# A change to a kernel

A Trainium2 kernel in Tile. Each change is traced through the code before it is run; then its result is given, and at the end why.

## The inputs

From the reference program:

~~~python
D_MODEL = 1024
BATCH = 1
SEQ = 4096
DEPTH = 1
CTX_LEN = 256
GRID_W = 64
D_HGRN = 512
HGRN_HEADS = 4
HGRN_HEAD_DIM = D_HGRN // HGRN_HEADS
HGRN_CHUNK = 64
D_CONV = 512
CONV_WIDTH = 31
D_MIX = D_HGRN + D_CONV
SPLITS = [D_HGRN, 2 * D_HGRN, 3 * D_HGRN, 4 * D_HGRN, 5 * D_HGRN,
          5 * D_HGRN + D_CONV, 5 * D_HGRN + 2 * D_CONV]
D_IN = 5 * D_HGRN + 3 * D_CONV
EPS = 1e-6
kernel_name = "hymba_hgrn2_conformer_dit_block"
_first_inputs = setup_inputs
_narrow_inputs = setup_inputs
_drawn_inputs = setup_inputs
def setup_inputs(seed: int = 0) -> dict:
    key = jax.random.key(seed)
    ks = jax.random.split(key, 20)
    nrm = jax.random.normal
    f32 = jnp.float32
    return {
        "x": nrm(ks[0], (BATCH, SEQ, D_MODEL), f32),
        "c": nrm(ks[1], (BATCH, D_MODEL), f32),
        "ctx": nrm(ks[2], (BATCH, CTX_LEN, D_MODEL), f32),
        "c_ctx": nrm(ks[3], (D_MODEL,), f32),
        "norm_g": 1.0 + 0.02 * nrm(ks[4], (DEPTH, D_MODEL), f32),
        "w_mod": 0.5 * D_MODEL ** -0.5 * nrm(ks[5], (DEPTH, D_MODEL, 3 * D_MODEL), f32),
        "b_mod": 0.02 * nrm(ks[6], (DEPTH, 3 * D_MODEL), f32),
        "w_in": D_MODEL ** -0.5 * nrm(ks[7], (DEPTH, D_MODEL, D_IN), f32),
        "lb_logits": 0.5 * nrm(ks[8], (DEPTH + 1, 2, D_HGRN), f32),
        "hgrn_norm_g": 1.0 + 0.02 * nrm(ks[9], (DEPTH, D_HGRN), f32),
        "conv_w": CONV_WIDTH ** -0.5 * nrm(ks[10], (DEPTH, CONV_WIDTH, D_CONV), f32),
        "conv_b": 0.02 * nrm(ks[11], (DEPTH, D_CONV), f32),
        "conv_ln_g": 1.0 + 0.02 * nrm(ks[12], (DEPTH, D_CONV), f32),
        "conv_ln_b": 0.02 * nrm(ks[13], (DEPTH, D_CONV), f32),
        "w_out": D_MIX ** -0.5 * nrm(ks[14], (DEPTH, D_MIX, D_MODEL), f32),
        "final_norm_g": 1.0 + 0.02 * nrm(ks[15], (D_MODEL,), f32),
    }
def setup_inputs(seed=0):
    import zlib
    import numpy as np
    out = dict(_first_inputs(seed))
    spreads = {}
    factors = {'ctx': 8.0,
     'c_ctx': 8.0,
     'norm_g': 8.0,
     'b_mod': 3.95,
     'hgrn_norm_g': 28.505,
     'conv_b': 24.531,
     'conv_ln_g': 40.192,
     'conv_ln_b': 39.072,
     'final_norm_g': 8.283}
    for name, (base, spread) in spreads.items():
        noise = np.random.default_rng([zlib.crc32(name.encode()), seed]).standard_normal(out[name].shape)
        drawn = base * np.exp(spread * noise) if base else spread * noise
        out[name] = __import__('jax').numpy.asarray(drawn.astype(out[name].dtype))
    for name, factor in factors.items():
        out[name] = (out[name] * factor).astype(out[name].dtype)
    return out
def setup_inputs(seed=0):
    out = dict(_narrow_inputs(seed))
    wider = {'hgrn_norm_g': 4.59, 'conv_ln_g': 4.67, 'conv_ln_b': 4.64, 'final_norm_g': 3.25}
    for name, times in wider.items():
        mean = out[name].mean()
        out[name] = (mean + times * (out[name] - mean)).astype(out[name].dtype)
    return out
def setup_inputs(seed=0):
    import zlib
    import numpy as np
    out = dict(_drawn_inputs(seed))
    spreads = {}
    factors = {}
    for name, (base, spread) in spreads.items():
        noise = np.random.default_rng([zlib.crc32(name.encode()), seed]).standard_normal(out[name].shape)
        drawn = base * np.exp(spread * noise) if base else spread * noise
        out[name] = __import__('jax').numpy.asarray(drawn.astype(out[name].dtype))
    for name, factor in factors.items():
        out[name] = (out[name] * factor).astype(out[name].dtype)
    return out
~~~

## The kernel

This version passes the check below. Parts that the changes do not touch are left out, as marked.

~~~python
from contextlib import ExitStack
import concourse.bass as bass
from concourse import mybir
from concourse._compat import with_exitstack
from concourse.masks import make_identity
F16 = mybir.dt.float16
BF16 = mybir.dt.bfloat16
F32 = mybir.dt.float32
F32R = mybir.dt.float32r
I32 = mybir.dt.int32
U8 = mybir.dt.uint8
AF = mybir.ActivationFunctionType
ALU = mybir.AluOpType
AX = mybir.AxisListType
PSUM = bass.MemoryType.PSUM
DRAM = bass.MemoryType.DRAM
P = 128
D = 1024
KC = D // P
T = 4096
TB = 256
NB = T // TB
CTX = 256
NH = 4
GW = 64
TAPS = 31
HALF = TAPS // 2
H = P // 2
EPS = 1e-6
LEVELS = (1, 2, 4, 8, 16, 32)
PASSES = ((0, 0), (1, 0), (0, 1))
G_Q, G_ZF, G_ZB, G_V, G_GA, G_U, G_UG, G_GB = range(8)
R_C, R_CC = 0, 8
R_NG, R_BM, R_LB, R_HG, R_CB, R_LG, R_LBI = 0, 8, 32, 48, 52, 56, 60
NROW = 64
def merge(*gens):
    runs = []
    for n, g in gens:
        runs.append([0, n, g])
    while runs:
        r = min(runs, key=lambda r: r[0] / r[1])
        try:
            next(r[2])
            r[0] += 1
        except StopIteration:
            runs.remove(r)
def chain(*gs):
    for g in gs:
        yield from g
def part(g, n):
    for _ in range(n):
        next(g)
        yield
def idle(n):
    for _ in range(n):
        yield
def rsqrt(nc, pool, out, v, n, tag, eng=None):
    eng = eng or nc.gpsimd
    y, t, h = out, pool.tile([P, n], F32, tag=tag + "t", name=tag + "t"), v
    nc.vector.tensor_scalar(y.bitcast(I32), v.bitcast(I32), -0.5, float(0x5F3759DF), ALU.mult, ALU.add)
    if n == 1:
        h = pool.tile([P, n], F32, tag=tag + "h", name=tag + "h")
        eng.tensor_scalar(h, v, -0.5, 0.0, ALU.mult, ALU.add)
    for _ in range(3):
# ... lines 65 to 67 left out
        else:
# ... lines 69 to 71 left out
            eng.tensor_tensor(y, y, t, ALU.mult)
def fap(t, off, dims):
    return bass.AP(t.tensor, t.offset + off, [list(t.ap[0])] + [list(d) for d in dims])
@with_exitstack
# ... lines 76 to 78 left out
):
# ... lines 80 to 82 left out
    cp = ctx.enter_context(tc.tile_pool(name="cp", bufs=1))
    sm = ctx.enter_context(tc.tile_pool(name="sm", bufs=2))
    dr = ctx.enter_context(tc.tile_pool(name="dr", bufs=1, space=DRAM))
    ps_pr = ctx.enter_context(tc.tile_pool(name="ps_pr", bufs=2, space=PSUM))
    ps_tr = ctx.enter_context(tc.tile_pool(name="ps_tr", bufs=2, space=PSUM))
    ps_lv = ctx.enter_context(tc.tile_pool(name="ps_lv", bufs=2, space=PSUM))
    ps_o = ctx.enter_context(tc.tile_pool(name="ps_o", bufs=2, space=PSUM))
    def const(shape, dt=F32, name=None):
        return cp.tile(shape, dt, tag=name, name=name)
    ident = const([P, P], name="ident")
# ... lines 93 to 97 left out
    s_b = const([P, NH, P], name="s_b")
    fb_all = const([P, T // P, NH], name="fb_all")
    lbv = const([P, 2, NH], name="lbv")
    oml = const([P, 2, NH], name="oml")
    gv = const([P, 2, KC], name="gv")
    shv = const([P, 2, KC], name="shv")
    ra = const([P, 2], name="ra")
    es = const([P, 2, 8], name="es")
    aTd = [dr.tile([P, 2, KC, TB], F16, tag=f"aTd{b}", name=f"aTd{b}") for b in range(NB)]
    opd = [dr.tile([P, NH * P], F32, tag=f"opd{g}", name=f"opd{g}") for g in range(T // P)]
    qbd = [dr.tile([P, NH * P], F32, tag=f"qbd{g}", name=f"qbd{g}") for g in range(T // P)]
    ubd = [dr.tile([P, NH * P], F32, tag=f"ubd{g}", name=f"ubd{g}") for g in range(T // P)]
    yrd = [dr.tile([P, 2, TB], F32, tag=f"yrd{b}", name=f"yrd{b}") for b in range(NB)]
    gud = [dr.tile([P, 2, TB], F32, tag=f"gud{b}", name=f"gud{b}") for b in range(NB)]
    gtd = dr.tile([P, D], F32, tag="gtd", name="gtd")
    gsd = dr.tile([2, D], F32, tag="gsd", name="gsd")
    w2d = {g: [dr.tile([P, 2, 2 * 512], F16, tag=f"w2d{g}_{i}", name=f"w2d{g}_{i}") for i in range(4)] for g in (G_GA, G_GB)}
    wod = [[dr.tile([P, KC, 512], F32, tag=f"wod{i}_{n}", name=f"wod{i}_{n}") for n in range(2)] for i in range(2)]
    def exponent(out_s, out_r, ssq):
        e = sm.tile([P, 2], F32, tag="expo", name="expo")[:, 0 : ssq.shape[1]]
        nc.vector.tensor_scalar(e, ssq, 2.0 ** -80, None, ALU.max)
        ei = e.bitcast(I32)
        nc.vector.tensor_scalar(ei, ei, 24, 23, ALU.logical_shift_right, ALU.logical_shift_left)
        nc.vector.tensor_scalar(out_r, e, 2.0 ** 64, None, ALU.mult)
        nc.vector.reciprocal(out_s, out_r)
        nc.vector.tensor_scalar(out_s, out_s, 2.0 ** 14, None, ALU.mult)
    sc2 = const([P, KC, 2], name="sc2")
    rwall = const([P, 8, 2], name="rwall")
    def group_scale(ssq, g):
        with tc.high_priority():
            tot = sm.tile([P, 1], F32, tag="tot", name="tot")
            nc.vector.tensor_reduce(tot, ssq, AX.X, ALU.add)
            pb = ps_lv.tile([P, 512], F32, tag="lv", name="pb")
            nc.tensor.matmul(pb[:, 0:1], ones, tot, start=True, stop=True)
            rw = rwall[:, g, :]
            tot2 = sm.tile([P, 1], F32, tag="tot2", name="tot2")
            nc.vector.tensor_copy(tot2, pb[:, 0:1])
            exponent(rw[:, 0:1], rw[:, 1:2], tot2)
    def evac_scale(g):
        for i in range(2):
            nc.vector.tensor_scalar(es[:, i, g : g + 1], rwall[:, g, 1:2], ra[:, i : i + 1], 2.0 ** -28, ALU.mult, ALU.mult)
    def split_chunk(hi, lo, st, g, dve=False):
        rw = rwall[:, g, 0:1]
        if dve:
            nc.vector.tensor_scalar(hi, st, rw, None, ALU.mult)
        else:
            nc.scalar.activation(hi, st, AF.Copy, scale=rw)
        nc.vector.scalar_tensor_tensor(lo, st, rw, hi, ALU.mult, ALU.subtract)
    def win_rows(g, k, n):
        return w_in[k * P : (k + n) * P, 512 * g : 512 * g + 512].rearrange("(k p) n -> p k n", p=P)
    wp = ctx.enter_context(tc.tile_pool(name="wp", bufs=1))
    e1 = ctx.enter_context(tc.tile_pool(name="e1", bufs=1))
    with ExitStack() as s1:
        W = {g: wp.tile([P, 2, KC, 512], F16, tag=f"w{g}", name=f"w{g}") for g in (G_ZF, G_V, G_U, G_UG)}
        pair = wp.tile([P, 2, 2, KC, 512], F16, tag="pair", name="pair")
        W[G_ZB], W[G_Q] = pair[:, 0], pair[:, 1]
        m1 = s1.enter_context(tc.tile_pool(name="m1", bufs=1))
        marks = {"sig": []}
        def after(ins):
            return tc.issue_after(ins.ins)
        def prep(src, r0, which, aT, spread=False):
            xt, ssq = [], sm.tile([P, 2], F32, tag="xssq", name="xssq")
            for i in range(2):
                t = e1.tile([P, D], F32, tag="xt", name="xt", bufs=2)
                nc.sync.dma_start(t, src[r0 + i * P : r0 + (i + 1) * P, :])
                xt.append(t)
            for i in range(2):
                junk = e1.tile([P, D], BF16, tag="A", name="junk")
                nc.scalar.activation(junk, xt[i], AF.Square, accum_out=ssq[:, i : i + 1])
            yield
            r = sm.tile([P, 2], F32, tag="xr", name="xr")
# ... lines 169 to 173 left out
            for hf in range(2):
                if spread and hf:
                    A = e1.tile([P, 4, TB], F32, tag="f", name="A2", bufs=2)
                else:
                    A = e1.tile([P, 4, TB], F32, tag="A", name="A")
                for k2 in range(2):
                    if spread and hf:
                        ps = ps_o.tile([P, 2, TB], F32, tag="o", name="ps_x")
                    else:
                        ps = ps_tr.tile([P, 2, TB], F32, tag="tr", name="ps_x")
# ... lines 184 to 194 left out
                marks["aT"] = nc.vector.tensor_tensor(aT[:, 1, sl, :], A, aT[:, 0, sl, :], ALU.subtract)
                yield
        N_PREP = 8
        def prep_rows(r0, aT):
            for i in range(2):
                t = e1.tile([P, D], F32, tag="xt", name="xt", bufs=2)
                hl = e1.tile([P, 2, D], F16, tag="A", name="hl")
                nc.sync.dma_start(t, x[r0 + i * P : r0 + (i + 1) * P, :])
                yield
                ssq = sm.tile([P, 1], F32, tag="xssq", name="xssq")
                nc.scalar.activation(hl[:, 0, :].bitcast(BF16), t, AF.Square, accum_out=ssq)
                nc.vector.tensor_scalar(ssq, ssq, 1.0 / D, EPS, ALU.mult, ALU.add)
                r = sm.tile([P, 1], F32, tag="xr", name="xr")
# ... lines 208 to 220 left out
        N_ROWS = 16
        def new_aT():
            return e1.tile([P, 2, KC, TB], F16, tag="aT", name="aT", bufs=2)
        def proj_cm(ps, w, aT, ct):
            for j in range(2):
                n = 0
                for wi, ai in PASSES:
                    for k in range(KC):
                        nc.tensor.matmul(ps[:, j, :], w[:, wi, k, (ct + j) * P : (ct + j + 1) * P], aT[:, ai, k, :],
                                         start=n == 0, stop=n == 23)
                        n += 1
                if j == 0:
                    yield
        def proj_v(which, aT, vt, i):
            pv = ps_pr.tile([P, 512], F32, tag="pr", name="pv")
            n = 0
            for wi, ai in PASSES:
                for k in range(KC):
                    nc.tensor.matmul(pv, aT[:, ai, k, i * P : (i + 1) * P], W[G_V][:, wi, k, :], start=n == 0, stop=n == 23)
                    n += 1
                    if n == 12:
                        yield
            nc.scalar.activation(vt, pv, AF.Copy, scale=es[:, which, G_V : G_V + 1])
            yield
        def proj_f(which, aT, fts):
            for d, g in ((0, G_ZF), (1, G_ZB)):
                for ct in (0, 2):
                    ps = ps_pr.tile([P, 2, TB], F32, tag="pr", name="ps_z")
                    yield from proj_cm(ps, W[g], aT, ct)
                    for gi in range(2):
                        ins = nc.scalar.activation(fts[gi][:, d, ct : ct + 2, :], ps[:, :, gi * P : (gi + 1) * P],
                                                   AF.Sigmoid, scale=es[:, which, g : g + 1])
                    marks["sig"].append(ins)
                    for gi in range(2):
                        for j in range(2):
                            fa = fts[gi][:, d, ct + j, :]
                            if gi:
                                nc.scalar.activation(fa, fa, AF.Identity, scale=oml[:, d, ct + j : ct + j + 1],
                                                     bias=lbv[:, d, ct + j : ct + j + 1])
                            else:
                                nc.vector.tensor_scalar(fa, fa, oml[:, d, ct + j : ct + j + 1], lbv[:, d, ct + j : ct + j + 1],
                                                        ALU.mult, ALU.add)
                    yield
        masks = m1.tile([P, len(LEVELS), H], U8, name="masks")
        s_f = m1.tile([P, NH, P], F32, name="s_f")
        S = 512
        def raw(g):
            return W[g].rearrange("p a k n -> p (a k n)").bitcast(F32).rearrange("p (k n) -> p k n", n=512)
        def new_X():
            return m1.tile([P, 4, S], F32, tag="X", name="X", bufs=2)
        def small_tiles():
            res = []
            for pool, tag, n, bufs in ((m1, "km", 3, 3), (e1, "gu0", 1, 1), (e1, "gu1", 1, 1), (e1, "gu2", 1, 1), (m1, "SC", 1, 1), (m1, "SD", 1, 1)):
                for _ in range(n):
                    res.append(pool.tile([P, 1, 512], F32, tag=tag, name="raw", bufs=bufs))
            return res
        def load_w(g, parts, k=0):
            for t in parts:
                n = t.shape[1]
                nc.sync.dma_start(t, win_rows(g, k, n))
                k += n
        def halves(t, n=4):
            return [t[:, i : i + n, :] for i in range(0, t.shape[1], n)]
        def scale_w(g, parts):
            ssq = sm.tile([P, 8], F32, tag="ssq", name="ssq")
            k = 0
            for i, t in enumerate(parts):
                n = t.shape[1]
                nc.scalar.activation(W[g].bitcast(BF16)[:, 0, k : k + n, :], t, AF.Square, accum_out=ssq[:, i : i + 1])
                k += n
            group_scale(ssq[:, 0 : len(parts)], g)
        def split_w(g, parts):
            k = 0
            for t in parts:
                n = t.shape[1]
                split_chunk(W[g][:, 0, k : k + n, :], W[g][:, 1, k : k + n, :], t, g, dve=k % 4 == 2)
                k += n
                yield
        rows = m1.tile([NROW, P], F32, tag="sg", name="rows")
        cols = m1.tile([16, P], F32, tag="KT", name="cols")
        cwr = m1.tile([TAPS, 512], F32, tag="yr", name="cwr")
        for r0, src in ((R_C, c[0]), (R_CC, c_ctx)):
            nc.sync.dma_start(cols[r0 : r0 + 8, :], src.rearrange("(r p) -> r p", p=P))
        MOD = (2, 3, 0, 1)
        mod_st = {2: halves(raw(G_UG)), 3: halves(raw(G_U)), 0: halves(raw(G_Q)), 1: [new_X(), new_X()]}
        def load_mod(j, n):
            for i in range(0, KC, n):
                nc.sync.dma_start(mod_st[j][i // 4][:, i % 4 : i % 4 + n, :],
                                  w_mod[i * P : (i + n) * P, 512 * j : 512 * j + 512].rearrange("(k p) n -> p k n", p=P))
# ... lines 310 to 324 left out
        pv1 = ps_lv.tile([P, 512], F32, tag="lv", name="pv1")
# ... lines 326 to 331 left out
        pv0 = ps_lv.tile([P, 512], F32, tag="lv", name="pv0")
# ... lines 333 to 338 left out
        pc0 = ps_lv.tile([P, 512], F32, tag="lv", name="pc0")
# ... lines 340 to 343 left out
        for j in MOD:
# ... lines 345 to 348 left out
            pm = ps_pr.tile([P, 512], F32, tag="pr", name="pm")
            for k in range(KC):
                nc.tensor.matmul(pm[0:2, :], sc2[:, k, :], mod_st[j][k // 4][:, k % 4, :], start=k == 0, stop=k == KC - 1)
            with tc.high_priority():
                mr = m1.tile([2, 512], F32, tag="ub", name="mr", bufs=2)
                nc.vector.tensor_copy(mr, pm[0:2, :])
                pt = ps_lv.tile([P, 512], F32, tag="lv", name="pt")
# ... lines 356 to 362 left out
        ta = const([P, 2], name="ta")
        bb = const([P, 2], name="bb")
        with tc.high_priority():
# ... lines 366 to 374 left out
            pb0 = ps_lv.tile([P, 512], F32, tag="lv", name="pb0")
# ... lines 376 to 391 left out
        gs = m1.tile([P, 2, D], F32, name="gs")
        pgs = ps_lv.tile([P, 512], F32, tag="lv", name="pgs")
        gsr = m1.tile([KC, 2, P], F32, tag="KT", name="gsr")
        for i, t in enumerate((gv, shv)):
            nc.tensor.transpose(pgs[0:KC, i * P : (i + 1) * P], t[:, 0, :], ident)
        nc.vector.tensor_copy(gsr.rearrange("k a p -> k (a p)"), pgs[0:KC, 0 : 2 * P])
        nc.sync.dma_start(gsd.rearrange("a (k p) -> k a p", p=P), gsr)
        nc.sync.dma_start(gs, bass.AP(gsd.tensor, gsd.offset, [[0, P], [D, 2], [1, D]]))
        aT0 = new_aT()
# ... lines 401 to 403 left out
        it = e1.tile([P, H], I32, tag="q", name="it", bufs=2)
        ip = e1.tile([P, H], I32, tag="q", name="ip", bufs=2)
# ... lines 406 to 425 left out
        N_LW = 4 + 4 + 8 + 8
        def new_f(gi):
            return e1.tile([P, 2, NH, P], F32, tag="f", name="f", bufs=2)
        def new_v():
            return m1.tile([P, NH, P], F32, tag="v", name="v", bufs=2)
        def double_f(ft, FL, h):
            n = S // (2 * h)
            if h == 1:
                a = fap(ft, 0, [[S, 2], [2, n]])
                b = fap(ft, 1, [[S, 2], [2, n]])
            else:
                a = fap(FL, flo(h), [[508, 2], [2, n]])
                b = fap(FL, flo(h) + 1, [[508, 2], [2, n]])
            nc.vector.tensor_tensor(fap(FL, flo(2 * h), [[508, 2], [1, n]]), a, b, ALU.mult)
        def flo(h):
            return {2: 0, 4: 256, 8: 384, 16: 448, 32: 480, 64: 496, 128: 504}[h]
        def half(ft, FL, h, b):
            n = S // (2 * h)
            if h == 1:
                return fap(ft, b, [[S, 2], [2, n]])
            return fap(FL, flo(h) + b, [[508, 2], [2, n], [0, h]])
        def xhalf(X, h, b, i0, step, cnt):
            n = S // (2 * h)
            dims = [[step, cnt], [2 * h, n]] + ([[1, h]] if h > 1 else [])
            return fap(X, i0 * S + b * h, dims)
        def keys_to_u(X, vt, d):
            pk = ps_tr.tile([P, NH, P], F32, tag="tr", name="pk")
            for hd in range(NH):
                nc.tensor.transpose(pk[:, hd, :], X[:, 3 * d, hd * P : (hd + 1) * P], ident)
            KT = m1.tile([P, NH, P], F32, tag="KT", name="KT", bufs=1)
            nc.scalar.copy(KT, pk)
            pu = ps_o.tile([P, NH, P], F32, tag="o", name="pu")
            for hd in range(NH):
                nc.tensor.matmul(pu[:, hd, :], KT[:, hd, :], vt[:, hd, :], start=True, stop=True)
            return pu
        def update(state, fcol, pu):
            for hd in range(NH):
                nc.vector.scalar_tensor_tensor(state[:, hd, :], state[:, hd, :], fcol[:, hd : hd + 1], pu[:, hd, :], ALU.mult, ALU.add)
        def new_FL():
            return m1.tile([P, 2, 508], F32, tag="FL", name="FL", bufs=2)
        def context(out_d):
            fc = [new_f(0), new_f(1)]
            yield from proj_f(1, aTc, fc)
            vc = []
            for i in range(2):
                v = new_v()
                yield from proj_v(1, aTc, v.rearrange("p a b -> p (a b)"), i)
                vc.append(v)
            out_d["c"] = (fc, vc)
        N_CTX = 14
        def context_states(fc, vc):
            Xs, FLs = [], []
            for gi in range(2):
                X = new_X()
# ... lines 480 to 483 left out
            while h < P:
                for gi in range(2):
                    X, FL = Xs[gi], FLs[gi]
                    for d in range(2):
# ... lines 488 to 493 left out
                        nc.vector.tensor_tensor(xa, xa, fa, ALU.mult)
                    double_f(fc[gi], FL, h)
                yield
                h *= 2
            f0, f1 = FLs[0][:, :, 504:508], FLs[1][:, :, 504:508]
            nc.vector.tensor_copy(s_f, keys_to_u(Xs[0], vc[0], 0))
            yield
            nc.vector.tensor_copy(s_b, keys_to_u(Xs[1], vc[1], 1))
            yield
            update(s_f, f1[:, 0, :], keys_to_u(Xs[1], vc[1], 0))
            yield
            update(s_b, f0[:, 1, :], keys_to_u(Xs[0], vc[0], 1))
            yield
        N_CST = 11
        def project_fq(aT, d):
            d["f"] = [new_f(0), new_f(1)]
            yield from proj_f(0, aT, d["f"])
            d["q"] = [e1.tile([P, NH, P], F32, tag="q", name="q", bufs=2) for _ in range(2)]
            for ct in (0, 2):
                ps = ps_pr.tile([P, 2, TB], F32, tag="pr", name="ps_q")
                yield from proj_cm(ps, W[G_Q], aT, ct)
                for gi in range(2):
                    nc.scalar.activation(d["q"][gi][:, ct : ct + 2, :], ps[:, :, gi * P : (gi + 1) * P], AF.Copy, scale=es[:, 0, G_Q : G_Q + 1])
                yield
        N_FQ = 12
        def project_uv(b, aT, d):
            for ct in (0, 2):
                ps = ps_pr.tile([P, 2, TB], F32, tag="pr", name="ps_g")
                yield from proj_cm(ps, W[G_UG], aT, ct)
                sg = m1.tile([P, 2, TB], F32, tag="sg", name="sg")
                nc.scalar.activation(sg, ps, AF.Sigmoid, scale=es[:, 0, G_UG : G_UG + 1])
                yield
                pu = ps_pr.tile([P, 2, TB], F32, tag="pr", name="ps_u")
                yield from proj_cm(pu, W[G_U], aT, ct)
                if b == NB - 1 and ct == 2:
                    gu = late["gu"][:, :, b * TB : (b + 1) * TB]
                else:
                    gu = e1.tile([P, 2, TB], F32, tag=f"gu{(2 * b + ct // 2) % 3}", name="gu")
                nc.vector.scalar_tensor_tensor(gu, pu, es[:, 0, G_U : G_U + 1], sg, ALU.mult, ALU.mult)
                if ct == 0:
                    d["gu"] = gu
                elif b < NB - 1:
                    nc.sync.dma_start(gud[b], gu)
                yield
            d["v"] = []
            for i in range(2):
                v = new_v()
                yield from proj_v(0, aT, v.rearrange("p a b -> p (a b)"), i)
                d["v"].append(v)
        N_UV = 12
        def row_conv(b, d):
            gu = d["gu"]
            acc = late["yc"][:, b % 2, 0:2, :] if b == NB - 1 else m1.tile([P, 2, TB], F32, tag="yr", name="yr")
            gr = [gu[:, i, :].rearrange("p (r w) -> p r w", w=GW) for i in range(2)]
            ar = [acc[:, i, :].rearrange("p (r w) -> p r w", w=GW) for i in range(2)]
            for i in range(2):
                nc.vector.tensor_scalar(ar[i], gr[i], convw[:, i, HALF : HALF + 1], vec[:, R_CB + i : R_CB + i + 1], ALU.mult, ALU.add)
            yield
            for j in range(TAPS):
                dl = j - HALF
                if dl == 0:
                    continue
                lo, hi = max(0, -dl), min(GW, GW - dl)
                for i in range(2):
                    nc.vector.scalar_tensor_tensor(ar[i][:, :, lo:hi], gr[i][:, :, lo + dl : hi + dl], convw[:, i, j : j + 1],
                                                   ar[i][:, :, lo:hi], ALU.mult, ALU.add)
                    yield
            if b < NB - 1:
                nc.sync.dma_start(yrd[b], acc)
            yield
        N_CONV = 2 * TAPS
        def hgrn(b, d):
            fts, Xs, FLs = d["f"], [new_X(), new_X()], [new_FL(), new_FL()]
            SD = m1.tile([P, 2, NH, H], F32, tag="SD", name="SD", bufs=1)
            def scores(keys, queries):
                pl = ps_lv.tile([P, 2, NH, H], F32, tag="lv", name="pl")
                for gi in range(2):
                    for hd in range(NH):
                        for t0 in (0, H):
                            nc.tensor.matmul(pl[t0 : t0 + H, gi, hd, :], keys[gi][:, hd, t0 : t0 + H], queries(gi, hd, t0), start=True, stop=True)
                return pl
            kaps = []
            for gi in range(2):
                X, q = Xs[gi], d["q"][gi]
                fr = fts[gi].rearrange("p d h t -> p d (h t)")
                nc.vector.tensor_scalar(fap(X, 0, [[3 * S, 2], [1, S]]), fr, -1.0, 1.0, ALU.mult, ALU.add)
                qr = q.rearrange("p h t -> p (h t)")
                nc.vector.tensor_tensor(X[:, 1, :], qr, fr[:, 1, :], ALU.mult)
                nc.vector.tensor_tensor(X[:, 2, :], qr, fr[:, 0, :], ALU.mult)
                kap = m1.tile([P, NH, P], F32, tag="km", name="kap", bufs=3)
                nc.vector.tensor_tensor(kap.rearrange("p h t -> p (h t)"), X[:, 0, :], X[:, 3, :], ALU.add)
# ... lines 585 to 589 left out
            for li, h in enumerate(LEVELS):
                n = S // (2 * h)
                kms = []
                for gi in range(2):
                    km = m1.tile([P, NH, P], F32, tag="km", name="km", bufs=3)
# ... lines 595 to 610 left out
            pl = ps_lv.tile([P, 2, NH, H], F32, tag="lv", name="pl")
# ... lines 612 to 616 left out
            for gi in range(2):
                f, X, FL, g = fts[gi], Xs[gi], FLs[gi], 2 * b + gi
                xa, xb = xhalf(X, h, 0, 0, S, 2), xhalf(X, h, 1, 2, S, 2)
                nc.vector.tensor_tensor(xa, xa, half(f, FL, h, 1), ALU.mult)
                nc.vector.tensor_tensor(xb, xb, half(f, FL, h, 0), ALU.mult)
                double_f(f, FL, h)
                nc.sync.dma_start(qbd[g], X[:, 1, :])
                nc.vector.tensor_copy(fb_all[:, g, :], FL[:, 1, 504:508])
                yield
            for gi in range(2):
                X, FL, v, g = Xs[gi], FLs[gi], d["v"][gi], 2 * b + gi
                SC = m1.tile([P, NH, P], F32, tag="SC", name="SC", bufs=1)
                for t0 in (0, H):
                    nc.scalar.copy(SC[t0 : t0 + H, :, t0 : t0 + H], SD[t0 : t0 + H, gi])
                    nc.scalar.copy(SC[t0 : t0 + H, :, H - t0 : P - t0], pl[t0 : t0 + H, gi])
                pu = keys_to_u(X, v, 0)
                yield
                po = ps_o.tile([P, NH, P], F32, tag="o", name="po")
                for hd in range(NH):
                    nc.tensor.matmul(po[:, hd, :], SC[:, hd, :], v[:, hd, :], start=True, stop=False)
                    nc.tensor.matmul(po[:, hd, :], X[:, 2, hd * P : (hd + 1) * P], s_f[:, hd, :], start=False, stop=True)
                update(s_f, FL[:, 0, 504:508], pu)
                osb = m1.tile([P, NH, P], F32, tag="ub", name="osb", bufs=2)
                nc.scalar.copy(osb, po)
                nc.sync.dma_start(opd[g], osb.rearrange("p h t -> p (h t)"))
                yield
                pu = keys_to_u(X, v, 1)
                ub = m1.tile([P, NH, P], F32, tag="ub", name="ub", bufs=2)
                nc.scalar.copy(ub, pu)
                nc.sync.dma_start(ubd[g], ub.rearrange("p h t -> p (h t)"))
                yield
        N_HGRN = 22
        def gate_rows():
            acc = e1.tile([P, D], F32, tag="A", name="gacc")
            for k in range(KC):
                t = e1.tile([P, D], F32, tag="xt", name="wmt", bufs=2)
                nc.sync.dma_start(t, w_mod[k * P : (k + 1) * P, 2 * D : 3 * D])
                if k == 0:
                    nc.vector.tensor_scalar(acc, t, sc2[:, k, 0:1], None, ALU.mult)
                else:
                    nc.vector.scalar_tensor_tensor(acc, t, sc2[:, k, 0:1], acc, ALU.mult, ALU.add)
                yield
            bt = e1.tile([P, D], F32, tag="xt", name="bt", bufs=2)
            nc.sync.dma_start(bt, bass.AP(b_mod.tensor, b_mod.offset + 2 * D, [[0, P], [1, D]]))
            for j in range(2):
                sl = slice(512 * j, 512 * j + 512)
                pg = ps_o.tile([P, 512], F32, tag="o", name="pg")
                nc.tensor.matmul(pg, ones, acc[:, sl], start=True, stop=True)
                nc.vector.tensor_tensor(bt[:, sl], bt[:, sl], pg, ALU.add)
            nc.sync.dma_start(gtd, bt)
            yield
        def scale_w2(g):
            ssq = sm.tile([P, 8], F32, tag="ssq", name="ssq")
            for i in range(4):
                t = e1.tile([P, 2, 512], F32, tag="xt", name="wst", bufs=2)
                junk = e1.tile([P, 2, 512], BF16, tag="A", name="sqj")
                nc.sync.dma_start(t, win_rows(g, 2 * i, 2))
                yield
                yield
                nc.scalar.activation(junk, t, AF.Square, accum_out=ssq[:, i : i + 1])
                yield
            group_scale(ssq[:, 0:4], g)
            evac_scale(g)
        def split_w2(g, i):
            t = e1.tile([P, 2 * 512], F32, tag="xt", name="wst", bufs=2)
            hl = e1.tile([P, 2, 2 * 512], F16, tag="A", name="hl")
            nc.sync.dma_start(t.rearrange("p (k n) -> p k n", n=512), win_rows(g, 2 * i, 2))
            yield
            split_chunk(hl[:, 0, :], hl[:, 1, :], t, g)
            nc.sync.dma_start(w2d[g][i], hl)
            yield
        def split_wo(k):
            for n in range(2):
                sl = slice(512 * n, 512 * n + 512)
                gw = e1.tile([P, 2, 512], F32, tag="xt", name="gw", bufs=2)
                hl = e1.tile([P, 2, 512], F32R, tag="A", name="hl")
# ... lines 693 to 709 left out
        W2, late = {}, {}
        def load_w2():
            def gate_w(g, old):
                W2[g] = wp.tile([P, 2, KC, 512], F16, tag=f"w{old}", name=f"w2_{g}")
                for i in range(4):
                    nc.sync.dma_start(W2[g][:, :, 2 * i : 2 * i + 2, :].rearrange("p a k n -> p a (k n)"), w2d[g][i])
            def columns(b):
                nc.sync.dma_start(late["gu"][:, :, b * TB : (b + 1) * TB], gud[b])
# ... lines 718 to 727 left out
            for n, old in ((0, G_U), (1, G_V)):
                W2[0, n] = wp.tile([P, KC, 512], F32R, tag=f"w{old}", name=f"wo0{n}")
# ... lines 730 to 739 left out
        for b in range(NB):
# ... lines 741 to 743 left out
            else:
                late["gu"] = wp.tile([P, 2, T], F32, tag="pair", name="gu_all")
                late["yc"] = e1.tile([P, 2, 4, TB], F32, tag="aT", name="ycs", bufs=2)
# ... lines 747 to 763 left out
    with ExitStack() as s2:
        Wa, Wb = W2[G_GA], W2[G_GB]
        gu_all, ycs = late["gu"], late["yc"]
        m2 = s2.enter_context(tc.tile_pool(name="m2", bufs=1, reuse_waits="tile"))
        ops = m2.tile([P, 2, NH, P], F32, name="ops")
        def load_block(b, d):
            d["aT"] = new_aT()
            nc.sync.dma_start(d["aT"], aTd[b])
        def gates(b, d):
            aT = d["aT"]
            d["ga"] = e1.tile([P, 2, 512], F32, tag="f", name="ga", bufs=2)
            for i in (1, 0):
                ps = ps_pr.tile([P, 512], F32, tag="pr", name="ps_ga")
                n = 0
                for wi, ai in PASSES:
                    for k in range(KC):
                        nc.tensor.matmul(ps, aT[:, ai, k, i * P : (i + 1) * P], Wa[:, wi, k, :], start=n == 0, stop=n == 23)
                        n += 1
                        if n % 8 == 0:
                            yield
                nc.scalar.activation(d["ga"][:, i, :], ps, AF.Silu, scale=es[:, 0, G_GA : G_GA + 1])
            d["gb"] = []
            for ct in (0, 2):
                ps = ps_pr.tile([P, 2, TB], F32, tag="pr", name="ps_gb")
                for j in range(2):
                    n = 0
                    for wi, ai in PASSES:
                        for k in range(KC):
                            nc.tensor.matmul(ps[:, j, :], Wb[:, wi, k, (ct + j) * P : (ct + j + 1) * P], aT[:, ai, k, :],
                                             start=n == 0, stop=n == 23)
                            n += 1
                            if n % 16 == 0 or n == 24:
                                yield
                if b % 2:
                    gb = e1.tile([P, 2, TB], F32, tag="q", name="gb", bufs=2)
                else:
                    gb = e1.tile([P, 2, TB], F32, tag=f"gu{2 - ct // 2}", name="gb")
                nc.scalar.activation(gb, ps, AF.Silu, scale=es[:, 0, G_GB : G_GB + 1])
                d["gb"].append(gb)
        N_GATE = 14
        def col_conv(b, d):
            yc = ycs[:, b % 2]
            d["yc"] = yc
            if b < NB - 1:
                nc.sync.dma_start(yc[:, 0:2, :], yrd[b])
            r0 = b * TB // GW
            nr = TB // GW
            for i in range(2):
                nc.vector.tensor_scalar(yc[:, 2 + i, :], gu_all[:, i, b * TB : (b + 1) * TB], convw[:, 2 + i, HALF : HALF + 1],
                                        vec[:, R_CB + 2 + i : R_CB + 3 + i], ALU.mult, ALU.add)
            yield
            for j in range(TAPS):
                dl = j - HALF
                lo, hi = max(r0, -dl), min(r0 + nr, GW - dl)
                if dl == 0:
                    continue
                for i in range(2):
                    if lo < hi:
                        ya = yc[:, 2 + i, (lo - r0) * GW : (hi - r0) * GW]
                        nc.vector.scalar_tensor_tensor(ya, gu_all[:, i, (lo + dl) * GW : (hi + dl) * GW], convw[:, 2 + i, j : j + 1],
                                                       ya, ALU.mult, ALU.add)
                    yield
        N_COL = 2 * TAPS - 1
        def load_group2(g, d):
            op = ops[:, g % 2]
            nc.sync.dma_start(op.rearrange("p h t -> p (h t)"), opd[g])
            qb = m2.tile([P, NH, P], F32, tag="qb", name="qb", bufs=1)
            nc.sync.dma_start(qb.rearrange("p h t -> p (h t)"), qbd[g])
            ub = m2.tile([P, NH, P], F32, tag="ub", name="ub", bufs=1)
            nc.sync.dma_start(ub.rearrange("p h t -> p (h t)"), ubd[g])
            d[g] = (op, ub, qb)
        def group_in(g, d):
# ... lines 836 to 839 left out
            xt = e1.tile([P, D], F32, tag="xt", name="xt", bufs=2)
            nc.sync.dma_start(xt, x[g * P : (g + 1) * P, :])
            pi = ps_lv.tile([P, NH, P], F32, tag="lv", name="pi")
# ... lines 843 to 848 left out
            ps = ps_tr.tile([P, 512], F32, tag="tr", name="ps_c")
            for j in range(4):
                nc.tensor.transpose(ps[:, j * P : (j + 1) * P], yc[:, j, tk], ident)
            bs = sm.tile([P, 6], F32, tag="bs", name="bs")
            ba = sm.tile([P, 2], F32, tag="ba", name="ba")
# ... lines 854 to 856 left out
            r = sm.tile([P, 1], F32, tag="lnr", name="lnr")
            rsqrt(nc, sm, r, ba[:, 1:2], 1, "lnr")
            nm = sm.tile([P, 1], F32, tag="lnm", name="lnm")
            nc.gpsimd.tensor_tensor(nm, ba[:, 0:1], r, ALU.mult)
            nc.gpsimd.tensor_scalar(nm, nm, -1.0, 0.0, ALU.mult, ALU.add)
            yn = e1.tile([P, NH, P], F32, tag="gu0", name="yn")
            nc.scalar.activation(yn.rearrange("p h t -> p (h t)"), ps, AF.Identity, scale=r, bias=nm)
            yield
            sq = sm.tile([P, NH], F32, tag="osq", name="osq")
            junk = m2.tile([P, 512], BF16, tag="junk", name="jk")
# ... lines 867 to 869 left out
            ro = sm.tile([P, NH], F32, tag="or", name="or")
            rsqrt(nc, sm, ro, sq, NH, "or")
            yield
            ps = ps_tr.tile([P, NH, P], F32, tag="tr", name="ps_d")
# ... lines 874 to 885 left out
            yh = m2.tile([P, 2, NH, P], F32R, tag="yh", name="yh", bufs=2)
            yl = m2.tile([P, 2, NH, P], F32R, tag="yl", name="yl", bufs=2)
# ... lines 888 to 890 left out
            ps = ps_tr.tile([P, NH, P], F32, tag="tr", name="ps_o")
# ... lines 892 to 897 left out
        N_IN = 7
        def group_out(g, d):
            yh, yl, h = d["y", g]
            hs = sm.tile([P, 2], F32, tag="hs", name="hs")
            for nh in range(2):
                sl = slice(nh * 512, nh * 512 + 512)
                py = ps_o.tile([P, 512], F32, tag="o", name="py")
# ... lines 905 to 912 left out
                junk = m2.tile([P, 512], BF16, tag="junk", name="jk")
                nc.scalar.activation(junk, h[:, sl], AF.Square, accum_out=hs[:, nh : nh + 1])
            r = sm.tile([P, 1], F32, tag="hr", name="hr")
            hv = sm.tile([P, 1], F32, tag="hv", name="hv")
# ... lines 917 to 921 left out
        N_OUT = 8
        NG = T // P
        ds = {b: {} for b in range(NB)}
        ds[NB - 1]["aT"] = aTs[NB - 1]
        merge((N_COL, col_conv(NB - 1, ds[NB - 1])), (N_GATE, gates(NB - 1, ds[NB - 1])))
        fng = e1.tile([P, D], F32, tag="A", name="fng")
        fg1 = final_norm_g.rearrange("(o n) -> o n", o=1)
        nc.sync.dma_start(fng, bass.AP(fg1.tensor, fg1.offset, [[0, P], [1, D]]))
        load_group2(NG - 1, ds[NB - 1])
        for n in range(2):
            W2[1, n] = m2.tile([P, KC, 512], F32R, tag=f"wo1{n}", name=f"wo1{n}")
# ... lines 933 to 953 left out
_INS = ["x", "c", "ctx", "c_ctx", "norm_g", "w_mod", "b_mod", "w_in", "lb_logits", "hgrn_norm_g",
        "conv_w", "conv_b", "conv_ln_g", "conv_ln_b", "w_out", "final_norm_g"]
_OUTS = [((1, T, D), "float32")]
def kernel(**inputs):
# ... lines 958 to 964 left out
    for name in _INS:
        a = _np.ascontiguousarray(inputs[name])
        arrays[f"in_{name}_dram"] = a
        args.append(nc.dram_tensor(f"in_{name}_dram", a.shape, _mybir.dt.from_np(a.dtype), kind="ExternalInput").ap())
    for i, (shape, dtype) in enumerate(_OUTS):
        dt = _mybir.dt.from_np(_np.dtype(dtype))
        args.append(nc.dram_tensor(f"out_{i}_dram", shape, dt, kind="ExternalOutput").ap())
# ... lines 972 to 977 left out
~~~

## The check

Each version is built for the chip and then run in the instruction-level simulator with its race detector on. The run must end, and the outputs must be finite and agree with the reference within bounds. A version can fail by a data race, a semaphore race, a deadlock, NaN or inf, wrong values, a read of memory that it has not written, or a refusal by the build. The simulator fills memory that was never written with NaN and refuses most reads of bytes that still belong to an earlier tile. Tile gives a tile its slot at its first write; tiles of one tag take their slots in the order in which the code first writes them, while other ready work may be reordered; a deadlock over slots is found when the kernel is built. The race detector takes semaphore waits and drains, with what follows from them, as order. Queue order serves between TensorE's matmuls and transposes, except in the row-tile case below; on another engine it does not order a compute instruction's write after an earlier compute instruction's read, whatever the distance. It also counts as data races, when nothing orders them, two engines on one PSUM bank and 32-partition quadrant, reads included; two matmuls from different row tiles of one tiling mode into one bank and quadrant; and two Pool instructions in which different Q7 cores both read or both write the same 16 partitions, the cores being counted from each operand's start partition. A wait on an engine's compute instruction covers its earlier compute instructions. Most reads of SBUF or PSUM bytes last written under another tensor's name are refused, padding included.

## Change 1, to the kernel above

~~~diff
--- before.py
+++ after.py
@@ -240,7 +240,7 @@
                     n += 1
                     if n == 12:
                         yield
-            nc.scalar.activation(vt, pv, AF.Copy, scale=es[:, which, G_V : G_V + 1])
+            nc.scalar.copy(vt, pv)
             yield
         def proj_f(which, aT, fts):
             for d, g in ((0, G_ZF), (1, G_ZB)):
@@ -254,12 +254,8 @@
                     for gi in range(2):
                         for j in range(2):
                             fa = fts[gi][:, d, ct + j, :]
-                            if gi:
-                                nc.scalar.activation(fa, fa, AF.Identity, scale=oml[:, d, ct + j : ct + j + 1],
-                                                     bias=lbv[:, d, ct + j : ct + j + 1])
-                            else:
-                                nc.vector.tensor_scalar(fa, fa, oml[:, d, ct + j : ct + j + 1], lbv[:, d, ct + j : ct + j + 1],
-                                                        ALU.mult, ALU.add)
+                            nc.scalar.activation(fa, fa, AF.Identity, scale=oml[:, d, ct + j : ct + j + 1],
+                                                 bias=lbv[:, d, ct + j : ct + j + 1])
                     yield
         masks = m1.tile([P, len(LEVELS), H], U8, name="masks")
         s_f = m1.tile([P, NH, P], F32, name="s_f")
@@ -270,7 +266,7 @@
             return m1.tile([P, 4, S], F32, tag="X", name="X", bufs=2)
         def small_tiles():
             res = []
-            for pool, tag, n, bufs in ((m1, "km", 3, 3), (e1, "gu0", 1, 1), (e1, "gu1", 1, 1), (e1, "gu2", 1, 1), (m1, "SC", 1, 1), (m1, "SD", 1, 1)):
+            for pool, tag, n, bufs in ((m1, "km", 3, 3), (e1, "gu0", 1, 1), (e1, "gu1", 1, 1), (e1, "gu2", 1, 1), (m1, "SD", 1, 1), (m1, "v16", 1, 1)):
                 for _ in range(n):
                     res.append(pool.tile([P, 1, 512], F32, tag=tag, name="raw", bufs=bufs))
             return res
@@ -296,8 +292,8 @@
                 split_chunk(W[g][:, 0, k : k + n, :], W[g][:, 1, k : k + n, :], t, g, dve=k % 4 == 2)
                 k += n
                 yield
-        rows = m1.tile([NROW, P], F32, tag="sg", name="rows")
-        cols = m1.tile([16, P], F32, tag="KT", name="cols")
+        rows = m1.tile([NROW, P], F32, tag="v16", name="rows")
+        cols = m1.tile([16, P], F32, tag="KT", name="cols", bufs=2)
         cwr = m1.tile([TAPS, 512], F32, tag="yr", name="cwr")
         for r0, src in ((R_C, c[0]), (R_CC, c_ctx)):
             nc.sync.dma_start(cols[r0 : r0 + 8, :], src.rearrange("(r p) -> r p", p=P))
@@ -391,7 +387,7 @@
                 pass
         gs = m1.tile([P, 2, D], F32, name="gs")
         pgs = ps_lv.tile([P, 512], F32, tag="lv", name="pgs")
-        gsr = m1.tile([KC, 2, P], F32, tag="KT", name="gsr")
+        gsr = m1.tile([KC, 2, P], F32, tag="KT", name="gsr", bufs=2)
         for i, t in enumerate((gv, shv)):
             nc.tensor.transpose(pgs[0:KC, i * P : (i + 1) * P], t[:, 0, :], ident)
         nc.vector.tensor_copy(gsr.rearrange("k a p -> k (a p)"), pgs[0:KC, 0 : 2 * P])
@@ -448,15 +444,24 @@
             n = S // (2 * h)
             dims = [[step, cnt], [2 * h, n]] + ([[1, h]] if h > 1 else [])
             return fap(X, i0 * S + b * h, dims)
-        def keys_to_u(X, vt, d):
-            pk = ps_tr.tile([P, NH, P], F32, tag="tr", name="pk")
-            for hd in range(NH):
-                nc.tensor.transpose(pk[:, hd, :], X[:, 3 * d, hd * P : (hd + 1) * P], ident)
-            KT = m1.tile([P, NH, P], F32, tag="KT", name="KT", bufs=1)
-            nc.scalar.copy(KT, pk)
+        def split_keys(X, d):
+            K = m1.tile([P, 2, S], F16, tag="KT", name="K", bufs=2)
+            kx = X[:, 3 * d, :]
+            nc.scalar.activation(K[:, 0, :], kx, AF.Copy, scale=2.0 ** 14)
+            nc.vector.scalar_tensor_tensor(K[:, 1, :], kx, 2.0 ** 14, K[:, 0, :], ALU.mult, ALU.subtract)
+            nc.sync.dma_start_transpose(kx.bitcast(F16).rearrange("p (c r) -> p c r", r=P), K.rearrange("p a n -> p (a n)"))
+        def split_values(v):
+            V = m1.tile([P, 2, S], F16, tag="v16", name="v16")
+            vr = v.rearrange("p h t -> p (h t)")
+            nc.scalar.activation(V[:, 0, :], vr, AF.Copy, scale=2.0 ** -14)
+            nc.vector.scalar_tensor_tensor(V[:, 1, :], vr, 2.0 ** -14, V[:, 0, :], ALU.mult, ALU.subtract)
+            return V
+        def keys_to_u(X, V, d):
+            K = X[:, 3 * d, :].bitcast(F16).rearrange("p (a h r) -> p a h r", a=2, r=P)
             pu = ps_o.tile([P, NH, P], F32, tag="o", name="pu")
             for hd in range(NH):
-                nc.tensor.matmul(pu[:, hd, :], KT[:, hd, :], vt[:, hd, :], start=True, stop=True)
+                for n, (ki, vi) in enumerate(PASSES):
+                    nc.tensor.matmul(pu[:, hd, :], K[:, ki, hd, :], V[:, vi, hd * P : (hd + 1) * P], start=n == 0, stop=n == 2)
             return pu
         def update(state, fcol, pu):
             for hd in range(NH):
@@ -496,13 +501,24 @@
                 yield
                 h *= 2
             f0, f1 = FLs[0][:, :, 504:508], FLs[1][:, :, 504:508]
-            nc.vector.tensor_copy(s_f, keys_to_u(Xs[0], vc[0], 0))
-            yield
-            nc.vector.tensor_copy(s_b, keys_to_u(Xs[1], vc[1], 1))
-            yield
-            update(s_f, f1[:, 0, :], keys_to_u(Xs[1], vc[1], 0))
-            yield
-            update(s_b, f0[:, 1, :], keys_to_u(Xs[0], vc[0], 1))
+            for gi in range(2):
+                for d in range(2):
+                    split_keys(Xs[gi], d)
+            cf = const([P, 1], name="cf")
+            nc.vector.tensor_scalar(cf, ra[:, 1:2], ta[:, 0:1], 2.0 ** -14, ALU.mult, ALU.mult)
+            V = split_values(vc[0])
+            nc.scalar.activation(s_f, keys_to_u(Xs[0], V, 0), AF.Copy, scale=cf)
+            yield
+            ub = m1.tile([P, NH, P], F32, tag="ub", name="ub", bufs=2)
+            nc.scalar.activation(ub, keys_to_u(Xs[0], V, 1), AF.Copy, scale=es[:, 1, G_V : G_V + 1])
+            yield
+            V = split_values(vc[1])
+            nc.scalar.activation(s_b, keys_to_u(Xs[1], V, 1), AF.Copy, scale=es[:, 1, G_V : G_V + 1])
+            yield
+            uf = m1.tile([P, NH, P], F32, tag="ub", name="uf", bufs=2)
+            nc.scalar.activation(uf, keys_to_u(Xs[1], V, 0), AF.Copy, scale=cf)
+            update(s_f, f1[:, 0, :], uf)
+            update(s_b, f0[:, 1, :], ub)
             yield
         N_CST = 11
         def project_fq(aT, d):
@@ -520,7 +536,7 @@
             for ct in (0, 2):
                 ps = ps_pr.tile([P, 2, TB], F32, tag="pr", name="ps_g")
                 yield from proj_cm(ps, W[G_UG], aT, ct)
-                sg = m1.tile([P, 2, TB], F32, tag="sg", name="sg")
+                sg = m1.tile([P, 2, TB], F32, tag="km", name="sg", bufs=3)
                 nc.scalar.activation(sg, ps, AF.Sigmoid, scale=es[:, 0, G_UG : G_UG + 1])
                 yield
                 pu = ps_pr.tile([P, 2, TB], F32, tag="pr", name="ps_u")
@@ -576,7 +592,7 @@
             for gi in range(2):
                 X, q = Xs[gi], d["q"][gi]
                 fr = fts[gi].rearrange("p d h t -> p d (h t)")
-                nc.vector.tensor_scalar(fap(X, 0, [[3 * S, 2], [1, S]]), fr, -1.0, 1.0, ALU.mult, ALU.add)
+                nc.scalar.activation(fap(X, 0, [[3 * S, 2], [1, S]]), fr, AF.Identity, scale=-1.0, bias=1.0)
                 qr = q.rearrange("p h t -> p (h t)")
                 nc.vector.tensor_tensor(X[:, 1, :], qr, fr[:, 1, :], ALU.mult)
                 nc.vector.tensor_tensor(X[:, 2, :], qr, fr[:, 0, :], ALU.mult)
@@ -620,31 +636,47 @@
                 nc.vector.tensor_tensor(xa, xa, half(f, FL, h, 1), ALU.mult)
                 nc.vector.tensor_tensor(xb, xb, half(f, FL, h, 0), ALU.mult)
                 double_f(f, FL, h)
+                for dirn in (1, 0) if b == NB - 1 and gi else (0, 1):
+                    split_keys(X, dirn)
                 nc.sync.dma_start(qbd[g], X[:, 1, :])
                 nc.vector.tensor_copy(fb_all[:, g, :], FL[:, 1, 504:508])
                 yield
-            for gi in range(2):
-                X, FL, v, g = Xs[gi], FLs[gi], d["v"][gi], 2 * b + gi
-                SC = m1.tile([P, NH, P], F32, tag="SC", name="SC", bufs=1)
+            last = b == NB - 1
+            def forward(gi, V):
+                X, v, g = Xs[gi], d["v"][gi], 2 * b + gi
+                SC = m1.tile([P, NH, P], F32, tag="km", name="SC", bufs=3)
                 for t0 in (0, H):
                     nc.scalar.copy(SC[t0 : t0 + H, :, t0 : t0 + H], SD[t0 : t0 + H, gi])
                     nc.scalar.copy(SC[t0 : t0 + H, :, H - t0 : P - t0], pl[t0 : t0 + H, gi])
-                pu = keys_to_u(X, v, 0)
+                pu = keys_to_u(X, V, 0)
                 yield
                 po = ps_o.tile([P, NH, P], F32, tag="o", name="po")
                 for hd in range(NH):
                     nc.tensor.matmul(po[:, hd, :], SC[:, hd, :], v[:, hd, :], start=True, stop=False)
                     nc.tensor.matmul(po[:, hd, :], X[:, 2, hd * P : (hd + 1) * P], s_f[:, hd, :], start=False, stop=True)
-                update(s_f, FL[:, 0, 504:508], pu)
-                osb = m1.tile([P, NH, P], F32, tag="ub", name="osb", bufs=2)
-                nc.scalar.copy(osb, po)
-                nc.sync.dma_start(opd[g], osb.rearrange("p h t -> p (h t)"))
-                yield
-                pu = keys_to_u(X, v, 1)
+                update(s_f, FLs[gi][:, 0, 504:508], pu)
+                osb = late["op"][:, gi] if last else m1.tile([P, NH, P], F32, tag="ub", name="osb", bufs=2)
+                nc.scalar.activation(osb, po, AF.Copy, scale=es[:, 0, G_V : G_V + 1])
+                if not last:
+                    nc.sync.dma_start(opd[g], osb.rearrange("p h t -> p (h t)"))
+                yield
+            def backward(gi, V):
+                pu = keys_to_u(Xs[gi], V, 1)
                 ub = m1.tile([P, NH, P], F32, tag="ub", name="ub", bufs=2)
-                nc.scalar.copy(ub, pu)
-                nc.sync.dma_start(ubd[g], ub.rearrange("p h t -> p (h t)"))
-                yield
+                nc.scalar.activation(ub, pu, AF.Copy, scale=es[:, 0, G_V : G_V + 1])
+                nc.sync.dma_start(ubd[2 * b + gi], ub.rearrange("p h t -> p (h t)"))
+                yield
+            if last:
+                yield from backward(1, split_values(d["v"][1]))
+                V = split_values(d["v"][0])
+                yield from forward(0, V)
+                yield from backward(0, V)
+                yield from forward(1, split_values(d["v"][1]))
+            else:
+                for gi in range(2):
+                    V = split_values(d["v"][gi])
+                    yield from forward(gi, V)
+                    yield from backward(gi, V)
         N_HGRN = 22
         def gate_rows():
             acc = e1.tile([P, D], F32, tag="A", name="gacc")
@@ -743,6 +775,7 @@
                 nc.sync.dma_start(aTd[b], aTs[b])
             else:
                 late["gu"] = wp.tile([P, 2, T], F32, tag="pair", name="gu_all")
+                late["op"] = e1.tile([P, 2, NH, P], F32, tag="A", name="ops")
                 late["yc"] = e1.tile([P, 2, 4, TB], F32, tag="aT", name="ycs", bufs=2)
             gens = [(N_HGRN, hgrn(b, d)), (N_CONV * 5 // 4, chain(idle(N_CONV // 4), row_conv(b, d)))]
             proj = [project_uv(b, aTs[b], d)]
@@ -765,7 +798,7 @@
         Wa, Wb = W2[G_GA], W2[G_GB]
         gu_all, ycs = late["gu"], late["yc"]
         m2 = s2.enter_context(tc.tile_pool(name="m2", bufs=1, reuse_waits="tile"))
-        ops = m2.tile([P, 2, NH, P], F32, name="ops")
+        ops = late["op"]
         def load_block(b, d):
             d["aT"] = new_aT()
             nc.sync.dma_start(d["aT"], aTd[b])
@@ -826,7 +859,8 @@
         N_COL = 2 * TAPS - 1
         def load_group2(g, d):
             op = ops[:, g % 2]
-            nc.sync.dma_start(op.rearrange("p h t -> p (h t)"), opd[g])
+            if g // 2 < NB - 1:
+                nc.sync.dma_start(op.rearrange("p h t -> p (h t)"), opd[g])
             qb = m2.tile([P, NH, P], F32, tag="qb", name="qb", bufs=1)
             nc.sync.dma_start(qb.rearrange("p h t -> p (h t)"), qbd[g])
             ub = m2.tile([P, NH, P], F32, tag="ub", name="ub", bufs=1)
@@ -924,7 +958,7 @@
         ds = {b: {} for b in range(NB)}
         ds[NB - 1]["aT"] = aTs[NB - 1]
         merge((N_COL, col_conv(NB - 1, ds[NB - 1])), (N_GATE, gates(NB - 1, ds[NB - 1])))
-        fng = e1.tile([P, D], F32, tag="A", name="fng")
+        fng = m2.tile([P, D], F32, name="fng")
         fg1 = final_norm_g.rearrange("(o n) -> o n", o=1)
         nc.sync.dma_start(fng, bass.AP(fg1.tensor, fg1.offset, [[0, P], [1, D]]))
         load_group2(NG - 1, ds[NB - 1])
~~~

### Trace

1. The hunks, in the diff's order.
 - `proj_v`: the evacuation loses its scale, so `v` stays in raw product units.
 - `proj_f`: the affine step on `fa` for gi=0 moves from VectorE to ScalarE.
 - `small_tiles`: tag `SC` is replaced by `v16`. `rows` moves from `sg` to `v16`; `cols` and `gsr` keep `KT`, now with bufs=2.
 - `split_keys`, `split_values`, `keys_to_u`: fp16 hi/lo splits. `K` uses tag `KT` bufs=2, `V` uses tag `v16` bufs=1. A DMA transpose writes into `X[:, 3 * d, :]`. Three matmuls run per head into `ps_o`.
 - `context_states`: scales `cf` and `es[:, 1, G_V]`, plus tiles `ub` and `uf`.
 - `project_uv`: `sg` goes to tag `km`.
 - `hgrn`: 1-f on ScalarE, `split_keys`, `SC` in `km`, `forward`/`backward`, and a special order in the last block.
 - `late["op"]`: a 4 KiB tile of tag `A`, replacing `ops` in m2. `load_group2` skips two loads. `fng` moves from `A` to m2.

2. Units. Is every consumer of raw `v` rescaled once? In a block `po` sums `SC @ v` and `q * s_f`, and `osb` applies `es[:, 0, G_V]`. `ub` applies the same scale. `pu` for `s_f` enters `update` unscaled, so `s_f` stays in raw block units. The keys carry 2^14 and the values 2^-14, which cancel in the product. The block path is consistent.

3. Context units. `s_f` must hold context values in block raw units, a factor es[1]/es[0] = ra1/ra0. `cf` is `ra[:, 1:2] * ta[:, 0:1] * 2^-14`. If `ta` is the `out_s` of `exponent`, that is 2^14/ra0 and the factor is exact. The lines that fill `ta` are left out. The `exponent` signature and the paired [P, 2] shapes fit this reading. `s_b` and `ub` use `es[:, 1, G_V]`, true units, as the later `ubd` data are.

4. Context algebra. The old code gave s_f = u(X0,v0,0), then f1*s_f + u(X1,v1,0); and s_b = u(X1,v1,1), then f0*s_b + u(X0,v0,1). The new code forms the same four products: `s_f` and `ub` from V of `vc[0]`, `s_b` and `uf` from V of `vc[1]`. Both updates follow. The yields there are still four, so 7 + 4 = 11 = `N_CST`.

5. fp16 range. Can V overflow? `exponent` halves the biased exponent of the sum of squares, so `out_r` = e*2^64 is at least the square root of that sum, and scaled W has norm at most 2^14. With a row side bounded the same way, |v| < 2^28 and V < 2^14. A key in [0,1] becomes at most 16384. Both fit in fp16. Typical V near 1 has a low part near 2^-12 and a relative error near 1e-7. The dropped lo*lo term is about 2^-22 relative. The row side's bound sits in hidden lines, but it already keeps `aT` in fp16.

6. Transpose layout. The source `K` is [128, 1024] fp16. The destination is `kx.bitcast(F16)`, 512 fp32 = 1024 fp16, viewed [128, 8, 128]. Block c = a*4 + h of the source becomes out[:, c, :] with tokens on partitions. `keys_to_u` reads `K[:, ki, hd, :]` with a=2, h=4, so c matches. The contraction is over tokens, as with the old `KT`. The Trainium skill's DMA page asks for HWDGE, a 2-byte dtype, an SBUF destination, partitions a multiple of 16 and 32-byte alignment. `nc.sync`, F16, SBUF, 128 and offsets of 3*2048 bytes meet these.

7. Transpose hazards. The same page warns that two transposing streams corrupt each other. Every printed DMA transpose is issued from `nc.sync`, one stream. The in-place overwrite of `kx` follows the ScalarE and VectorE reads of `kx` on the same tile, a dependency Tile tracks. `qbd` takes `X[:, 1, :]` and `po` takes `X[:, 2, ...]`, neither of which is overwritten (only 0 and 3 are). The score matmuls reading X are earlier in the code.

8. PSUM groups in `keys_to_u`. Each head runs start at n=0 and stop at n=2 before the next head begins. A later start clears bits for the bank, but finished heads keep their data. The [P,4,128] fp32 tile is exactly one 2 KiB bank. No open group is broken.

9. ScalarE operands. `AF.Identity, scale=-1.0, bias=1.0` takes SBUF in and out, with patterns [2,512] on both sides. The affine uses [P,1] pointers as before. `AF.Copy, scale=cf` has the form of the earlier `scale=es[...]`. The skill allows scale and bias as immediates.

10. Tag `KT`. `K` is 2 KiB with two slots; each call's two writes and its DMA finish without another `KT` tile. Four calls in the context rotate freely. `cols` and `gsr` both declare bufs=2, so the tag is uniform.

11. Tag `v16`. `rows` comes first, then the `raw` tiles, then V. `rows` is freed after its transpose, which needs its loads, `ident` and a `lv` slot. Each V is read by both of its `keys_to_u` calls before the next `split_values` in code order: V0 then V1 in context; V1, V0, V1 in the last block. No later V is written between a V and its last reader.

12. Tag `km`, 3 slots: `raw`, kap, km, `sg`, `SC`. Could `sg` hold a slot for ever? It is read by the `gu` product, which needs a `ps_pr` projection and a `gu` slot. Once the `raw` tiles are gone, that slot, (2b + ct//2) % 3, is freed by `row_conv` of an earlier block or by a store, neither of which uses `km`. `SC` is freed by `po`, which needs `ps_o`: `pu` holds one bank, `po` the other, and `update` then frees `pu`. No cycle appears.

13. Tag `A`, bufs=1. `late["op"]` is first written in `forward(0)` of block 15 and lives into phase 2. Any `A` tile after that would wait on phase 2 reads. The printed phase 2 user was `fng`, now moved to m2. `prep_rows` of block 15 precedes. Whether block 15's merge still traces a `split_wo` is in hidden lines 747 to 763; no printed line puts one there.

14. Who writes `ops` for groups 30 and 31? `late["op"][:, gi]` with g = 30 + gi, and `ops[:, g % 2]` gives 0 and 1, matching. The skip `g // 2 < NB - 1` holds for g <= 29 only. A load for group 29 into `ops[:, 1]` is ordered after group 31's reads on the same tile.

15. Last-block order. `backward(1)` needs `d["v"][1]` three yields earlier than before. `project_uv` appends it on its 13th step, and hgrn reaches this point after 16 of 22 yields. Old code needed `v[0]` (11th step) there. The generator weights of block 15 are left out, so two extra steps cannot be checked. Yield totals are unchanged: 3 per group.

16. Space. m1: sg -2, SC -2, v16 +2, KT +2 KiB, net zero. m2: ops -4, fng +4 KiB. e1: `late["op"]` is 4 KiB in a 4 KiB tag. Nothing grows.

17. Weighing. No printed line gives a fault. The riskiest access is the fp16 transpose into the X tile, closed by the matching c = a*4 + h view and Tile's tracking on one tile. Remaining doubt lies in tag `A` and the `d["v"][1]` timing in block 15. The forecast is that the version passes.

Verdict before the run: it passes the check (chance of passing: 77 in 100).

### Result

The version passed the check.

## Why change 1 passed

A near version deadlocked:

~~~text
DeadlockException: Deadlock detected!
Tile xt_19032 (needed by I-19033, InstDMACopy from kernel.py::875) is waiting for a slot of tag 'xt' (without tag= or offset=, a tile's tag is its name) of pool 'e1' (bufs=2); all of that tag's slots are held by xt_18563, xt_18766.
Tile v16_18225 (needed by I-18226, InstActivation from kernel.py::456) is waiting for a slot of tag 'v16' (without tag= or offset=, a tile's tag is its name) of pool 'm1' (bufs=1); all of that tag's slots are held by v16_18222.
[cut]
~~~

From that version to this one:

~~~diff
--- before.py
+++ after.py
@@ -668,9 +668,9 @@
                 yield
             if last:
-                Vs = {gi: split_values(d["v"][gi]) for gi in (1, 0)}
-                yield from backward(1, Vs[1])
-                yield from forward(0, Vs[0])
-                yield from forward(1, Vs[1])
-                yield from backward(0, Vs[0])
+                yield from backward(1, split_values(d["v"][1]))
+                V = split_values(d["v"][0])
+                yield from forward(0, V)
+                yield from backward(0, V)
+                yield from forward(1, split_values(d["v"][1]))
             else:
                 for gi in range(2):
~~~

The version could most easily have broken on tag `v16`, whose single slot is shared by every V that `split_values` makes. In the last block `yield from backward(1, split_values(d["v"][1]))` reads its V once. `V = split_values(d["v"][0])` then serves `forward(0, V)` and `backward(0, V)`, and a fresh `split_values(d["v"][1])` serves `forward`. Each V's last reader therefore precedes the next V's first write.

The near version wrote `Vs = {gi: split_values(d["v"][gi]) for gi in (1, 0)}`, making both tiles before any reader. Its message says `v16_18225` waits for the only slot, held by `v16_18222`; these are likely `Vs[0]` and `Vs[1]`. `Vs[1]` is held until `forward(1, Vs[1])`, which comes after `forward(0, Vs[0])`. The `pu` tiles of `ps_o` are first written in code order. So the holder's release needs the waiter's data.

The rule, from the check's text and the message, is that a tile takes its slot at its first write; each V here keeps it until its readers are done. The `xt` line in the message is likely a consequence; the cut text does not show its link. The build found the near version's deadlock, so no program reached a chip.

The trace in hindsight. Step 11 decided it: "No later V is written between a V and its last reader".

Step 5 is false: "`out_r` is at least the square root". For an odd biased exponent the halving rounds down, so a sum of 1.9 gives 1 against about 1.38. The bound gains √2 a side, so V stays below about 2^15, still inside fp16.

Step 11 misstates "read by both of its `keys_to_u` calls": in the last block each V of `d["v"][1]` has one reader.

Step 16's "Nothing grows" is false: `const([P, 1], name="cf")` adds 4 bytes per partition before padding.

Steps 3, 5, 13 and 15 leaned on left-out lines. The pass settles for the simulator the context scale and fp16 range on the tested inputs; tag `A` and `d["v"][1]` being ready were settled by the build.

To carry over. When a change adds a one-slot tag whose tiles are made by a helper, list each tile's first write and last reader in code order, especially in a reordered last block. Two made before the first's last reader deadlock if that reader depends on the second.
